# A change to a kernel

A Trainium2 kernel in raw Bass. Each change is traced through the code before it is run; then its result is given, and at the end why.

## The inputs

From the reference program:

~~~python
D_MODEL = 1024
BATCH = 1
SEQ = 256
DEPTH = 1
D_PLE = 256
RWKV_WIDTH = D_MODEL // 2
RWKV_HEAD = 64
RWKV_HEADS = RWKV_WIDTH // RWKV_HEAD
DECAY_LORA = 64
AAA_LORA = 64
GATE_LORA = 128
GN_EPS = RWKV_HEAD * 1e-5
DIFF_WIDTH = D_MODEL // 2
DIFF_HEADS = 4
DIFF_HEAD_DIM = DIFF_WIDTH // DIFF_HEADS // 2
SUBLN_EPS = 1e-5
Q_BLOCK = 128
D_FF = 4 * D_MODEL
NORM_EPS = 1e-6
RWKV_COLS = 3 * RWKV_WIDTH + DECAY_LORA + AAA_LORA + GATE_LORA
ATTN_COLS = 3 * DIFF_WIDTH
GATE_COLS = 2 * D_MODEL
IN_COLS = RWKV_COLS + ATTN_COLS + GATE_COLS
DEPTH_2 = 2
HEAD_DIM = 64
N_HEADS = D_MODEL // HEAD_DIM
D_MIX = N_HEADS * HEAD_DIM
H_A = N_HEADS // 2
H_B = N_HEADS - H_A
H_C = N_HEADS // 2
H_D = N_HEADS - H_C
D_FF_2 = 256 * ((8 * D_MODEL + 3 * 256 - 1) // (3 * 256))
FFN_RES_WEIGHT = 0.5
MOBA_BLOCK = 256
MOBA_TOPK = 3
MOBA_Q_BLOCK = 64
DILATED_BRANCHES = ((128, 1), (512, 4), (2048, 16))
ROPE_THETA = 10000.0
RMS_EPS = 1e-6
N_EVEN = (DEPTH_2 + 1) // 2
def setup_inputs(seed=0):
    out = dict(first_inputs(seed))
    for name, value in second_inputs(seed + 1).items():
        if name != "x":
            out[name + "_2"] = value
    return out
def setup_inputs(seed=0):
    import zlib
    import numpy as np
    out = dict(_drawn_inputs(seed))
    spreads = {}
    factors = {'rwkv_w2': 8.0,
     'rwkv_a0': 3.825,
     'rwkv_a2': 4.428,
     'rwkv_k_k': 7.146,
     'rwkv_k_a': 3.362,
     'rwkv_lnx_w': 3.559,
     'rwkv_lnx_b': 8.0,
     'lam_k1': 2.771,
     'lam_k2': 4.343,
     'norm_ple_g': 8.0,
     'norm_ffn1_2': 4.858,
     'norm_mix_2': 3.583,
     'g_q_b_2': 8.0,
     'g_k_b_2': 8.0,
     'b_f_2': 3.969,
     'g_q_c_2': 8.0,
     'g_k_c_2': 22.07,
     'g_q_d_2': 24.315,
     'g_k_d_2': 23.197,
     'norm_ffn2_2': 5.701}
    for name, (base, spread) in spreads.items():
        noise = np.random.default_rng([zlib.crc32(name.encode()), seed]).standard_normal(out[name].shape)
        drawn = base * np.exp(spread * noise) if base else spread * noise
        out[name] = jnp.asarray(drawn.astype(out[name].dtype))
    for name, factor in factors.items():
        out[name] = (out[name] * factor).astype(out[name].dtype)
    return out
~~~

## The kernel

This version passes the check below. Parts that the changes do not touch are left out, as marked.

~~~python
import math
from contextlib import ExitStack
import numpy as np
import concourse.bass as bass
from concourse import mybir
F = mybir.dt.float32
R = mybir.dt.float32r
ALU = mybir.AluOpType
ACT = mybir.ActivationFunctionType
AX = mybir.AxisListType
S = 256
D = 1024
EPS = 1e-6
# ... lines 14 to 18 left out
NSPL = 3
PIECE = 2048
FINE = 2
PAIRS = 4
CHUNK = 64
PART_AT = {"Q0": 0, "Q1": 512, "K0": 1024, "K1": 1536, "V0": 2048, "V1": 2560}
# ... lines 25 to 34 left out
    def deep(name, layer, kt, c0, w=1024):
# ... lines 36 to 38 left out
    def into_x(name, layer, kt, turn=0):
# ... lines 40 to 60 left out
    for layer in range(2):
# ... lines 62 to 75 left out
    at, n = {}, 0
    for name, w in COLS:
        at[name] = n
# ... lines 79 to 84 left out
    at, n = {}, 0
    for name, w in CONSTS:
        at[name] = (n, w)
# ... lines 88 to 90 left out
    at, n = const_at()
# ... lines 92 to 130 left out
    at, n = {}, 0
    for name, w in SMALL:
        at[name] = (n, w)
        n += w
    return at, n
class Sig:
    def __init__(self, sem):
        self.sem = sem
        self.n = 0
    def add(self):
        self.n += 1
        return self.n
class Named(Sig):
    def __init__(self, sem):
        Sig.__init__(self, sem)
        self.at = {}
# ... lines 147 to 158 left out
def program(nc, ws, xin, pin, colsin, constin, smallin, rowin, out):
    plan = stream_plan()
    CA, NCOL = col_at()
    KA, NK = const_at()
    SA, NS_ = small_at()
    with ExitStack() as ctx:
        def sem(name):
            return ctx.enter_context(nc.semaphore(name))
# ... lines 167 to 175 left out
        used = Sig(sem("piece_used"))
        full = [sem(f"bank_full{i}") for i in range(8)]
        free = [sem(f"bank_free{i}") for i in range(8)]
        dve_own = sem("dve_own")
        act_own = sem("act_own")
# ... lines 181 to 189 stand in the diff
        rwkv_a = Named(sem("rwkv_act"))
        rwkv_k = Named(sem("rwkv_keys"))
        rwkv_v = Named(sem("rwkv_dve"))
        eye_v = Sig(sem("with_eye"))
        diff_a = Sig(sem("diff_act"))
        diff_v = Sig(sem("diff_dve"))
        gate_a = Sig(sem("gate_act"))
        merge_v = Sig(sem("merge_dve"))
        merge_a = Sig(sem("merge_act"))
        half_a = Sig(sem("half_act"))
        ff_v = Sig(sem("ff_dve"))
        ff_a = Sig(sem("ff_act"))
# ... lines 202 to 207 stand in the diff
        qn_v = [Sig(sem(f"qk_dve{j}")) for j in range(2)]
        fg_a = Sig(sem("forget_act"))
        fg_v = Sig(sem("forget_dve"))
        head_a = Sig(sem("head_act"))
        head_v = Sig(sem("head_dve"))
# ... lines 213 to 224 left out
        X = fixed("X", [128, 2, D])
# ... lines 226 to 230 left out
        st = fixed("st", [128, 352])
# ... lines 232 to 250 left out
        def K(name, rows=128):
# ... lines 252 to 259 left out
        def cK(name, i):
            o, _ = KA[name]
# ... lines 262 to 264 left out
        rstd = [st[:, 4:5], st[:, 5:6]]
# ... lines 266 to 282 left out
        low = ar.here()
# ... lines 284 to 295 left out
        sq = ar([128, 4, S])
# ... lines 297 to 301 left out
        sw2, r2, k2, kk2 = (t.rearrange("p c (b n) -> p c b n", b=2) for t in (sw[:, :, :], rT, kT, kkb[:, :, :]))
# ... lines 303 to 313 left out
        TB = [[c_ar([128, 8, 64]) for _ in range(6)],
# ... lines 315 to 317 left out
        m1 = [TB[blk][4][:, :, :].rearrange("p (c m) n -> p c (m n)", m=2) for blk in range(2)]
        m2 = [TB[blk][5][:, :, :].rearrange("p (c m) n -> p c (m n)", m=2) for blk in range(2)]
# ... lines 320 to 373 left out
        script = []
# ... lines 375 to 386 left out
        def emit(kind, **fields):
            for eng in [k for k in fields if k in due]:
                cur[0] = max(cur[0], due[eng]) + fields.pop(eng)
                due[eng] = cur[0]
                cur[0] += HANDOVER
            fields["kind"] = kind
            script.append(fields)
            return fields
        def take(scratch=False):
# ... lines 396 to 462 left out
        def cols_step(i, j, u, k, nk, src, slot, needs, wide=False):
# ... lines 464 to 494 left out
        def wide_piece(name, layer, c, needs, begin, evac):
            piece_check(name, layer, 0, c)
            i = next_piece[0]
            yield from split(i)
            sls = []
            for u in range(2):
                yield from room(1)
                sls.append(take())
                for k in range(0, 8, FINE):
                    cols_step(i, 0, u, k, 8, "h", sls[u], needs, True)
                    if k + FINE < 8:
                        yield "pe"
                begin(sls[u], c, u)
                if u == 1:
                    piece_done(i, sls[1])
                    evac(sls[1], c, i + NSPL, sls[0])
# ... lines 511 to 522 stand in the diff
                for n, (name, layer, c, begin, evac) in enumerate(jobs):
                    assert plan[i0 + n][:5] == (name, layer, 0, 8, c)
                    for u in range(2):
                        if half == 0:
                            yield from room(1)
                            sls[n, u] = take()
                        for k in range(4 * half, 4 * half + 4, FINE):
                            cols_step(i0 + n, 0, u, k, 8, "h", sls[n, u], needs, True)
                            if k + FINE == 8:
# ... lines 532 to 549 stand in the diff
            if src == "h":
                cur[0] = max(cur[0], h_due[b, kt // 4])
            cur[0] = max(cur[0], lo_due[i])
            emit("rows", pe=3 * 0.227, i=i, b=b, c=cut, k=k, kt=kt, per=per, src=src, slot=slot, opens=opens,
                 closes=closes, uses=uses, need=unmet(need))
        def rows_mat(name, layer, kts, c, width, src, needs, evac, holds=False):
# ... lines 556 to 560 left out
            for n in range(np_):
# ... lines 562 to 564 left out
                for b in range(2):
                    for h in range(nh):
                        closes = n == np_ - 1
                        last = (b, h) == (1, nh - 1)
# ... lines 569 to 584 left out
        def rows_into_x(name, layer, kts, src, needs, evac, nm, have=None, turn=0):
# ... lines 586 to 636 left out
        xt = {(b, h): (x_in[b][h], 16) for b in range(2) for h in range(2)}
        def nothing():
            pass
        class Norm:
# ... lines 641 to 654 left out
            def low(self, b, h):
                self.v[b, h] = h_lo.add()
                emit("n_low", dve=0.7, b=b, h=h, n=self.v[b, h])
                h_due[b, h] = cur[0]
            def stat(self, b, h):
                table = not self.squares and self.table
                if not self.squares:
# ... lines 662 to 674 stand in the diff
                    self.low(0, 0)
                    emit_hi(j)
                    self.first_piece = j
                elif (b, h) == (0, 1):
                    self.part(1, 0)
                    self.low(1, 0)
                    self.stat(0, 0)
                elif (b, h) == (1, 1):
# ... lines 683 to 686 left out
                    self.low(0, 1)
                    self.last_piece = j
            def finish(self, rows=True):
                def a():
# ... lines 691 to 697 stand in the diff
                        self.diag()
                    emit_hi(self.last_piece)
                    emit_lo(self.last_piece)
# ... lines 701 to 707 stand in the diff
                give(sl)
                self.done = True
            def h_needs(self, k, b=None):
                return (h_lo.sem, self.v[1 if b is None else b, k // 4])
        class FinalNorm(Norm):
            def __init__(self, gname):
                Norm.__init__(self, gname)
                f = CA["final_norm_g"]
                emit("f_gain", a=self.g, b=cols[:, f:f + 8], v=fin_v.add())
# ... lines 717 to 726 left out
            def follow(self, b, h, j):
# ... lines 728 to 736 left out
                elif (b, h) == (1, 1):
# ... lines 738 to 741 left out
                    self.low(0, 1)
            def finish(self):
                def a():
                    self.part(1, 1)
                    self.stat(0, 1)
                    emit_hi(self.last_piece)
                    self.gain(0, 0)
                    self.low(1, 1)
# ... lines 750 to 775 stand in the diff
            cur[0] = 0.0
            for _ in gen:
                cur[0] = 0.0
        def weave(tracks, fill, pool=(), depth=0):
# ... lines 780 to 782 left out
            def begin(gen, filler=False, pooled=False, serves=False, lead=0.0):
# ... lines 784 to 797 left out
            while pool or not all(x["serves"] for x in live):
# ... lines 799 to 824 left out
                elif x["eng"] is None:
                    x["eng"] = "pe"
                    x["stuck"] = len(script) == n
            weaving[0] = False
# ... lines 829 to 835 stand in the diff
        nm.low(0, 0)
        nm.low(1, 0)
# ... lines 838 to 841 left out
        nm.low(0, 1)
        nm.low(1, 1)
        emit_hi(1)
        nm.stat(0, 0)
        nm.stat(1, 0)
# ... lines 847 to 853 stand in the diff
        emit_lo(2)
        emit("shift_prep")
# ... lines 856 to 961 left out
        def rwkv_block(blk):
# ... lines 963 to 965 left out
            def score(l, r, outs, over=None):
                yield "pe"
                yield from room(2)
                sls = [take(), take()]
# ... lines 970 to 976 left out
            def prods(*jobs):
                sls = []
# ... lines 979 to 1007 left out
            last = at_[5]
# ... lines 1009 to 1022 left out
        def rwkv_chain():
            old = None
            for blk in range(2):
# ... lines 1026 to 1028 left out
                for q in range(2):
                    w = state["own", blk]
                    if old:
                        yield "pe"
                        yield from room(2)
                        sls = [take(), take()]
# ... lines 1035 to 1060 left out
        def rwkv_out(blk):
# ... lines 1062 to 1073 left out
            sls = [take(), take()]
# ... lines 1075 to 1112 left out
        def gates():
            while ("gn_root", 1) not in state or "d_root" not in state or ("gB", 1) not in state:
                yield None
            for g in "BA":
                for half in range(2):
                    yield "act"
                    emit("gate_sig", act=1.1 + 1.3 * (gate_a.n == 0), g=g, half=half, slot=state["g" + g, half],
                         table=gate_a.n == 0, v=gate_a.add())
# ... lines 1121 to 1247 left out
        for c in range(0, 1024, 512):
            straight(cols_piece("w_proj_a", 0, c, "oa", lambda k: (rwkv_v.sem, max(rwkv_v.at["oal0"], rwkv_v.at["oal1"])), pa))
        emit("x_again", v=merge_v.n)
# ... lines 1251 to 1257 stand in the diff
        r_at = {}
        def relu_half(sl, c, u):
            r_at[c, u] = second_half("relu", sl, c, u, f_at.get(c // 128 - 4))
        def relu(sl, c, nxt, other):
            n = c // 128
            emit("relu", slot=sl, other=other, n=n, halves=(r_at[c, 0], r_at[c, 1]), v_r=ff_v.add(), v_hi=ff_a.add(), v=ff_v.add())
# ... lines 1264 to 1266 left out
        spread(wide_two([("w_ff1", 0, 0, relu_half, relu), ("w_ff1", 0, 256, relu_half, relu)], nm.h_needs), nm.finish())
        for c in range(512, 4096, 256):
            straight(wide_piece("w_ff1", 0, c, nm.h_needs, relu_half, relu))
        emit("p_split", v_hi=ple_a.add(), v=ple_v.add())
        p_v = ple_v.n
        plo_at = {}
# ... lines 1273 to 1279 stand in the diff
            emit("ple_gate", slot=sl, b=b, h=h, rstd=gate_nm.rstd, plo=plo_at[b, h], x=xt[b, h], v=ple_v.add())
            xt[b, h] = (ple_v.sem, ple_v.n)
        gate_nm = nm
        nm = FinalNorm("norm_ffn1_2")
        straight(rows_into_x("w_ple_gate", 0, 8, "h", gate_nm.h_needs, ple_gate, nm))
        def swiglu(n, layer, nm, nxt_nm):
            at_ = {}
            sig = {}
            halves = {}
            def gate_half(sl, c, u):
                halves["gate", c, u] = second_half("gate", sl, c, u, at_.get(c // 128 - 4))
            def up_half(sl, c, u):
                halves["up", c, u] = second_half("up", sl, c, u, at_.get(c // 128 - 4))
            def gate(sl, c, nxt, other):
# ... lines 1294 to 1296 left out
            def up(sl, c, nxt, other):
                m = c // 128
                emit("up", slot=sl, other=other, halves=(halves["up", c, 0], halves["up", c, 1]), j=(c // 256) % 2, m=m, sig=sig[c], v_u=ff_v.add(), v_hi=ff_a.add(), v=ff_v.add(),
# ... lines 1300 to 1302 left out
                    next_split["lo"] = nxt + 1
                    lo_due[nxt] = cur[0]
# ... lines 1305 to 1315 stand in the diff
            wn = ("w_in_ab_2", "w_in_cd_2")[layer]
            q_at, k_at, v_at, m_at = {}, {}, {}, {}
            todo = []
            over = set()
            def finish():
                for _ in range(2):
                    yield "pe"
                for f in nm.finish():
                    if f is not nothing:
                        f()
                        yield "pe"
# ... lines 1327 to 1354 left out
            def normed(part):
# ... lines 1356 to 1361 left out
                def evac(sl, b, h):
                    slots.append(sl)
                    if b == 1:
                        todo.append((slots, qk_, g, gs, n0, 0.125 if qk_ == "Q" else 1.0))
# ... lines 1366 to 1383 left out
            def vv(half):
                def evac(sl, b, h):
                    emit("vv", act=0.7, slot=sl, b=b, h=half, rstd=nm.rstd)
                    if b == 1:
                        v_at[half] = (free[sl.b], sl.n)
                return evac
            def turned(qk_, c0, scale, at):
                def evac(sl, c, nxt):
                    n = (c - c0) // 128
                    emit("qk_a", dve=0.75, slot=sl, qk=qk_, n=n, scale=scale)
                    at[n] = at[n + 1] = (free[sl.b], sl.n)
                    if nxt:
                        emit_lo(nxt)
# ... lines 1397 to 1399 left out
            def projections():
                for part in PARTS[layer]:
                    if part[0] == "V":
                        yield from rows_mat(wn, 0, 8, PART_AT[part], 512, "h", nm.h_needs, vv(int(part[1])))
                    elif layer == 0 and part[1] == "0":
                        while not nm.done:
                            yield None
                        c0, scale, at = PART_AT[part], 0.125 if part == "Q0" else 1.0, q_at if part == "Q0" else k_at
# ... lines 1408 to 1489 left out
            tracks = [finish(), norms(0, count), norms(1, count)]
            if layer == 1:
                tracks.append(forget())
# ... lines 1493 to 1502 stand in the diff
        def tensor_program(e):
            def claim(sl):
                if sl.n > 1:
                    e.wait_ge(free[sl.b], sl.n - 1)
            def read_out(sl):
                e.wait_ge(free[sl.b], sl.n)
            def half(n):
# ... lines 1510 to 1517 left out
            for s in script:
# ... lines 1519 to 1683 left out
                elif kind == "solve":
# ... lines 1685 to 1687 left out
                    m, src, rows = TB[s["blk"]][s["m"]], TB[s["blk"]][s["src"]], half(s["q"])
# ... lines 1689 to 1692 left out
                elif kind == "state":
# ... lines 1694 to 1696 left out
                    blk, rows = s["blk"], half(s["q"])
# ... lines 1698 to 1791 left out
                elif kind == "sb_z":
# ... lines 1793 to 1797 left out
                    for c0, k0, q0, q1 in ((0, 0, 0, 256), (256, 128, 128, 256)):
                        for p, z in enumerate(s["slots"]):
                            rows = slice(64 * p, 64 * p + 64)
# ... lines 1801 to 1812 left out
                elif kind == "soft":
# ... lines 1814 to 1820 left out
                    for q, (a0, a1) in enumerate(((0, 128), (128, 384))):
                        for p, z in enumerate(s["slots"]):
                            rows = slice(64 * p, 64 * p + 64)
# ... lines 1824 to 1853 left out
        def scalar_program(e):
            own = [0]
            def ready(sl):
                e.wait_ge(full[sl.b], sl.f)
            def read_out(sl):
                e.wait_ge(free[sl.b], sl.n)
            def after_own():
                own[0] += 1
                e.wait_ge(act_own, own[0])
            for s in script:
                kind = s["kind"]
                sl = s.get("slot")
                if kind == "hi":
# ... lines 1867 to 1870 left out
                    e.copy(hi[j % NSPL][:, :], raw[j % NRAW][:, :]).then_inc(hi_ready, 1)
# ... lines 1872 to 1875 left out
                elif kind == "n_stat":
# ... lines 1877 to 1882 left out
                    if s["v"] > 1:
                        e.wait_ge(x_squared.sem, s["v"] - 1)
                    if s["scaled"]:
                        e.wait_ge(fin_a.sem, s["scaled"])
# ... lines 1887 to 1898 stand in the diff
                    e.wait_ge(fin_v.sem, s["v"])
                    if s["v_a"] > 1:
                        e.wait_ge(fin_a.sem, s["v_a"] - 1)
# ... lines 1902 to 1919 stand in the diff
                    read_out(sl)
                    c, u_ = s["c"] // 128, ub[s["i"]]
                    e.activation(C[:, c, :], u_[:, 0, 1:S + 1], ACT.Copy, scale=st[:, 128 + c:129 + c])
                    e.activation(C[:, c + 1, :], u_[:, 1, 1:S + 1], ACT.Copy,
                                 scale=st[:, 129 + c:130 + c]).then_inc(c_part.sem, 1)
# ... lines 1925 to 1939 left out
                elif kind == "mid_exp":
                    e.preload_act_table_set(LN_EXP)
                    e.wait_ge(rwkv_v.sem, rwkv_v.at["mid"])
                    e.activation(emid, mid2, ACT.Exp, scale=-GAMMA).then_inc(rwkv_a.sem, 1)
                elif kind == "decay_exp":
                    e.wait_ge(rwkv_v.sem, rwkv_v.at["cx"])
                    e.activation(EP[:, :, :, :], cum[:, :, :, :], ACT.Exp, scale=-GAMMA).then_inc(rwkv_a.sem, 1)
                    e.activation(sw[:, :, :], sw[:, :, :], ACT.Exp, scale=-GAMMA).then_inc(rwkv_a.sem, 1)
                    e.wait_ge(rwkv_a.sem, rwkv_a.at["ep"])
                    e.activation(cum[:, :, :, :], cum[:, :, :, :], ACT.Exp, scale=GAMMA).then_inc(rwkv_a.sem, 1)
# ... lines 1950 to 1958 left out
                elif kind == "kk_root":
                    for x in s["slots"]:
                        read_out(x)
                    e.activation(sq[:, :, :], sq[:, :, :], ACT.Ln, scale=float(2 ** 30)).then_inc(act_own, 1)
                    after_own()
                    e.activation(sq[:, :, :], sq[:, :, :], ACT.Exp, scale=-0.5, bias=lnsh).then_inc(rwkv_k.sem, 1)
# ... lines 1965 to 1984 left out
                elif kind == "solve_out":
                    rows = slice(64 * s["q"], 64 * s["q"] + 64)
                    ready(sl)
                    e.copy(TB[s["blk"]][s["dst"]][rows, :, :], b8(sl)[rows, :, :]).then_inc(free[sl.b], 1)
# ... lines 1989 to 2043 left out
                    e.wait_ge(rstd_ready.sem, s["rstd"])
# ... lines 2045 to 2060 left out
                    e.copy(half_to[s["to"]][s["j"]][:, s["u"], :], b2(sl)[:, 1, :]).then_inc(half_a.sem, 1)
# ... lines 2062 to 2073 left out
                    e.wait_ge(rstd_ready.sem, s["rstd"])
# ... lines 2075 to 2085 left out
                    e.wait_ge(rstd_ready.sem, s["rstd"])
# ... lines 2087 to 2101 left out
                elif kind == "vv":
                    e.wait_ge(rstd_ready.sem, s["rstd"])
                    ready(sl)
                    e.activation(VV[:, s["b"], 512 * s["h"]:512 * s["h"] + 512], banks[sl.b][:, :], ACT.Copy,
                                 scale=rstd[s["b"]]).then_inc(free[sl.b], 1)
# ... lines 2107 to 2128 left out
                elif kind == "sb_exp":
                    ET = ETb[s["i"]]
                    read_out(sl)
                    e.activation(ET[:, :, :], ET[:, :, :], ACT.Exp).then_inc(head_a.sem, 1)
# ... lines 2133 to 2148 left out
        def vector_program(e):
            own = [0]
            def ready(sl):
                e.wait_ge(full[sl.b], sl.f)
            def read_out(sl):
                e.wait_ge(free[sl.b], sl.n)
            def after_own():
                own[0] += 1
                e.wait_ge(dve_own, own[0])
            def newton(y, m, t, to):
                e.tensor_tensor(t, y, y, ALU.mult).then_inc(dve_own, 1)
                after_own()
                e.tensor_tensor(t, t, m, ALU.mult).then_inc(dve_own, 1)
                after_own()
                e.tensor_scalar(t, t, -0.5, 1.5, ALU.mult, ALU.add).then_inc(dve_own, 1)
                after_own()
                return e.tensor_tensor(to, y, t, ALU.mult)
# ... lines 2166 to 2170 left out
            def add_halves(s, to):
                kind, j = s["kind"], s.get("j", s.get("n", 0) // 2 % 2)
                for u, x in enumerate((s["other"], s["slot"])):
                    e.wait_ge(half_a.sem, s["halves"][u])
                    e.tensor_tensor(to[:, u, :], b2(x)[:, 0, :], half_to[kind][j][:, u, :], ALU.add).then_inc(free[x.b], 1)
# ... lines 2176 to 2182 left out
            for s in script:
# ... lines 2184 to 2187 left out
                elif kind == "n_part":
                    b, h, n = s["b"], s["h"], s["n"]
                    g = s["g"][:, 4 * h:4 * h + 4].rearrange("p (k o) -> p k o", o=1)
                    if n > 2:
                        e.wait_ge(h_lo.sem, n - 2)
                    ready(sl)
                    e.tensor_tensor(n4[n % 2], b4(sl), bc(g, 2, 128), ALU.mult).then_inc(free[sl.b], 1)
                elif kind == "n_low":
                    b, h, n = s["b"], s["h"], s["n"]
                    hh = HH[:, 4 * h:4 * h + 4, 128 * b:128 * b + 128]
# ... lines 2198 to 2216 stand in the diff
                elif kind == "n_rows":
                    ready(sl)
                    e.tensor_copy(RB[:, :], banks[sl.b][:, 0:256]).then_inc(free[sl.b], 1)
                    read_out(sl)
                elif kind == "f_gain":
                    e.tensor_tensor(st[:, 150:158], s["a"], s["b"], ALU.mult).then_inc(fin_v.sem, 1)
                    e.wait_ge(fin_v.sem, s["v"])
                elif kind == "f_scale":
                    o = slice(512 * s["h"], 512 * s["h"] + 512)
                    e.wait_ge(s["turned"][0], s["turned"][1])
# ... lines 2227 to 2262 stand in the diff
                    o_ = CA["rwkv_mu"]
                    kk0, ka0 = CA["rwkv_k_k"], CA["rwkv_k_a"]
# ... lines 2265 to 2269 left out
                    e.tensor_scalar(st[:, 146:150], cols[:, ka0:ka0 + 4], -1.0, 1.0, ALU.mult, ALU.add).then_inc(dve_own, 1)
# ... lines 2271 to 2281 left out
                elif kind == "scan":
# ... lines 2283 to 2288 left out
                    t.then_inc(dve_own, 1)
# ... lines 2290 to 2296 left out
                elif kind == "kk_max":
                    u = s["u"]
                    ready(sl)
                    e.tensor_scalar(sq[:, 2 * u:2 * u + 2, :], b2(sl), 1e-24, None, ALU.max).then_inc(free[sl.b], 1)
                elif kind == "kk_norm":
                    e.wait_ge(rwkv_k.sem, rwkv_k.at["rn"])
                    e.tensor_tensor(kkb[:, :, :], kkb[:, :, :], sq[:, :, :], ALU.mult).then_inc(rwkv_v.sem, 1)
                elif kind == "alpha_beta":
                    e.wait_ge(rwkv_v.sem, rwkv_v.at["kk"])
                    e.wait_ge(rwkv_a.sem, rwkv_a.at["in"])
                    e.tensor_tensor(AR[:, :, :, 0, :], kk2, sw2, ALU.mult).then_inc(dve_own, 1)
# ... lines 2308 to 2319 left out
                elif kind == "rho":
                    e.wait_ge(c_ready.sem, 5)
                    e.wait_ge(rwkv_a.sem, max(rwkv_a.at["ep"], rwkv_a.at["emid"]))
                    e.tensor_tensor(AR[:, :, :, 1, :], r2, EP[:, :, :, :], ALU.mult).then_inc(rwkv_v.sem, 1)
# ... lines 2324 to 2361 left out
                elif kind == "from_out":
                    rows = slice(64 * s["q"], 64 * s["q"] + 64)
# ... lines 2364 to 2426 left out
                    e.wait_ge(diff_a.sem, s["v_a"])
# ... lines 2428 to 2551 left out
                    e.scalar_tensor_tensor(dst, b2(sl), s["scale"], RB2, ALU.mult, ALU.mult).then_inc(free[sl.b], 1)
# ... lines 2553 to 2556 left out
                    e.wait_ge(qn_a[j].sem, s["v_a"])
# ... lines 2558 to 2561 left out
                elif kind == "qn_scale":
# ... lines 2563 to 2565 left out
                    e.wait_ge(qn_a[j].sem, s["v_a"])
                    newton(sy, ss, sz, sr).then_inc(dve_own, 1)
                    after_own()
                    for b, x in enumerate(s["slots"]):
                        root = sr[:, 8 * b:8 * b + 8].rearrange("p (h o) -> p h o", o=1)
# ... lines 2571 to 2573 left out
                elif kind == "qn_rope":
# ... lines 2575 to 2583 left out
                    else:
                        e.tensor_tensor(z4[:, :, :, 0:32], q4[:, :, :, 32:64], tab(gs[:, :, 0:32]), ALU.mult)
                        e.tensor_tensor(z4[:, :, :, 32:64], q4[:, :, :, 0:32], tab(gs[:, :, 32:64]),
                                        ALU.mult).then_inc(dve_own, 1)
                        after_own()
                        e.tensor_tensor(q4, q4, tab(g[:, :, :]), ALU.mult).then_inc(dve_own, 1)
                        after_own()
                        e.tensor_tensor(q4, q4, z4, ALU.add).then_inc(qn_v[j].sem, 1)
                elif kind == "fg_w":
                    e.wait_ge(fg_a.sem, s["v_a"])
# ... lines 2594 to 2600 left out
                elif kind == "fg_sum":
                    z, x = cf[:, 0, :], cf[:, 1, :]
                    e.wait_ge(fg_a.sem, s["v_a"])
                    e.scalar_tensor_tensor(z, z, 0.0, x, ALU.min, ALU.subtract).then_inc(dve_own, 1)
                    after_own()
                    e.tensor_tensor_scan(x, bc(K("ones128", 8)[:, 0:1], 1, 256), z, 0.0, ALU.mult,
                                         ALU.add).then_inc(dve_own, 1)
                    after_own()
                    e.tensor_scalar(z, x, -1.0, None, ALU.mult).then_inc(fg_v.sem, 1)
                elif kind == "sb_keep":
                    E, ET = Eb[s["i"]], ETb[s["i"]]
                    e.wait_ge(head_a.sem, s["z"])
                    e.scalar_tensor_tensor(E[:, :, :], ET[:, :, :], 0.0, E[:, :, :], ALU.max, ALU.add).then_inc(dve_own, 1)
# ... lines 2614 to 2635 left out
                elif kind == "soft_div":
                    E, sc = Eb[s["i"]], st[:, 48 + 16 * s["i"]:64 + 16 * s["i"]]
                    e.wait_ge(head_a.sem, s["e"])
                    e.reciprocal(sc[:, 12:16], sc[:, 8:12]).then_inc(dve_own, 1)
# ... lines 2640 to 2642 left out
                        t = e.tensor_scalar(E[:, p, 128:384], E[:, p, 128:384], sc[:, 13 + 2 * p:14 + 2 * p], None, ALU.mult)
                    t.then_inc(head_v.sem, 1)
                elif kind == "o_lo":
# ... lines 2646 to 2651 stand in the diff
                    i = j % NRAW
                    e.wait_ge(lo_ready, j + 1)
                    e.dma_start(raw[i][:, :], ws[j + NRAW]).then_inc(raw_in[i], 16)
            e.dma_start(cols[:, :], colsin).then_inc(first_in, 16)
            e.dma_start(ident, constin[:, 0:128]).then_inc(first_in, 16)
            def load_x(b, h):
                o = slice(512 * h, 512 * h + 512)
                e.dma_start(X[:, b, o], xin[:, b, o]).then_inc(x_in[b][h], 16)
            for b in range(2):
                load_x(b, 0)
            for s in script:
# ... lines 2663 to 2685 left out
                elif kind == "store":
                    for n, (from_, v) in enumerate(s["x"]):
                        o = slice(512 * (n % 2), 512 * (n % 2) + 512)
                        e.wait_ge(from_, v)
                        e.dma_start(out[:, n // 2, o], X[:, n // 2, o]).then_inc(out_done, 16)
                    e.wait_ge(out_done, 64)
        block = ctx.enter_context(nc.Block())
        @block.sync
        def _(e):
            sync_program(e)
        @block.scalar
        def _(e):
            scalar_program(e)
# ... lines 2699 to 2704 stand in the diff
def kernel(**inputs):
    import concourse.bacc as bacc
# ... lines 2707 to 2710 left out
    for i, (name, layer, k0, nk, c0, w) in enumerate(plan):
# ... lines 2712 to 2749 left out
~~~

## The check

Each version is built for the chip and then run in the instruction-level simulator with its race detector on. The run must end, and the outputs must be finite and agree with the reference within bounds. A version can fail by a data race, a semaphore race, a deadlock, NaN or inf, wrong values, a read of memory that it has not written, or a refusal by the build. The simulator fills memory that was never written with NaN and refuses most reads of bytes that still belong to an earlier tile.

## Change 1, to the kernel above

~~~diff
--- before.py
+++ after.py
@@ -181,9 +181,9 @@
         h_hi = Sig(sem("h_hi"))
         h_lo = Sig(sem("h_lo"))
         x_squared = Sig(sem("x_squared"))
-        mean_ready = Sig(sem("mean_ready"))
-        root_ready = Sig(sem("root_ready"))
+        pool_own = sem("pool_own")
         rstd_ready = Sig(sem("rstd_ready"))
+        factors = Sig(sem("token_factors"))
         diag_ready = Sig(sem("diag_ready"))
         c_part = Sig(sem("c_part"))
         c_ready = Sig(sem("c_ready"))
@@ -202,6 +202,7 @@
         ple_a = Sig(sem("ple_act"))
         ple_v = Sig(sem("ple_dve"))
         fin_v = Sig(sem("final_dve"))
+        fin_p = Sig(sem("final_pool"))
         fin_a = Sig(sem("final_act"))
         tab_ready = Sig(sem("rope_tables"))
         qn_a = [Sig(sem(f"qk_act{j}")) for j in range(2)]
@@ -511,12 +512,12 @@
                     for sl in sls:
                         give(sl)
                 yield "pe"
-        def wide_two(jobs, needs, third=None):
+        def wide_two(jobs, needs, ahead=(), rows=None):
             i0 = next_piece[0]
             sls = {}
             def out(n):
                 evac = jobs[n][4]
-                evac(sls[n, 1], jobs[n][2], 0 if third else i0 + n + NSPL, sls[n, 0])
+                evac(sls[n, 1], jobs[n][2], 0 if ahead else i0 + n + NSPL, sls[n, 0])
                 for u in range(2):
                     give(sls[n, u])
             for half in range(2):
@@ -532,18 +533,24 @@
                                 begin(sls[n, u], c, u)
                                 if u == 1:
                                     piece_done(i0 + n, sls[n, 1])
-                                    if third:
+                                    if ahead:
                                         emit_lo(i0 + n + NSPL)
                             yield "pe"
-                        if (half, n, u) == (1, 1, 0) and not third:
+                        if (half, n, u) == (1, 1, 0) and not ahead:
                             out(0)
-            if third:
-                name, layer, c, begin, evac = third
+            if ahead:
                 late = []
+                name, layer, c, begin, evac = ahead[0]
                 yield from wide_piece(name, layer, c, needs, begin, lambda *args: late.append(args))
+                name, layer, c, begin, up_evac = ahead[1]
+                last = wide_piece(name, layer, c, needs, begin, up_evac)
+                for _ in range(0, 8, FINE):
+                    yield next(last)
+                rows()
                 out(0)
                 out(1)
                 evac(*late[0])
+                yield from last
             else:
                 out(1)
         def rows_part(i, b, h, k, kt, per, cut, src, slot, need, opens, closes, uses):
@@ -662,13 +669,11 @@
                     self.scratch = take(scratch=True)
                 emit("n_stat", act=0.8, b=b, h=h, x=xt[b, h], table=table, slot=self.scratch, v=x_squared.add(), scaled=0)
                 self.squares.append(x_squared.n)
-            def mean(self):
-                self.at_mean = mean_ready.add()
-                emit("n_mean", dve=0.4, sq=self.squares[-1], slot=self.scratch, v=self.at_mean)
+            def root(self):
                 give(self.scratch)
-            def root(self):
                 self.rstd = rstd_ready.add()
-                emit("n_root", act=0.6, dve=0.8, v_mean=self.at_mean, v_root=root_ready.add(), v=self.rstd)
+                emit("n_root", sq=self.squares[-1], slot=self.scratch, v=self.rstd)
+                factors.add()
             def follow(self, b, h, j):
                 if (b, h) == (1, 0):
                     self.part(0, 0)
@@ -691,7 +696,6 @@
                     self.part(1, 1)
                     self.stat(1, 1)
                     self.low(1, 1)
-                    self.mean()
                 def b():
                     self.root()
                     if rows:
@@ -701,7 +705,7 @@
                 return [a, b, nothing, nothing, nothing, self.rows] if rows else [a, b]
             def diag(self):
                 self.at_diag = diag_ready.add()
-                emit("n_diag", dve=0.6, v=self.rstd)
+                emit("n_diag", dve=0.6, v=self.rstd, low=h_lo.n)
             def rows(self):
                 sl = take()
                 emit("n_rows", pe=0.5, dve=0.45, slot=sl, v_diag=self.at_diag)
@@ -750,26 +754,25 @@
                     self.stat(1, 1)
                     self.gain(1, 0)
                     emit_lo(self.last_piece)
+                def b():
                     self.gain(0, 1)
                     self.gain(1, 1)
-                    emit("f_table")
-                    self.first_root()
-                return [a] + [nothing] * 5 + [self.second_root, self.diag] + [nothing] * 3 + [self.rows, self.move]
-            def first_root(self):
+                    self.roots()
+                    self.diag()
+                return [a] + [nothing] * 5 + [b]
+            def roots(self):
                 give(self.scratch)
-                s = emit("f_root", sq=self.squares[-1], slot=self.scratch, v_a=fin_a.n)
-                s["m1"], s["r1"], s["y1"], s["m2"] = fin_v.add(), fin_a.add(), fin_v.add(), fin_v.add()
-                self.scale, self.second = s["y1"], s["m2"]
-            def second_root(self):
                 self.rstd = rstd_ready.add()
-                emit("f_end", m2=self.second, r2=fin_a.add(), v=self.rstd)
+                self.scale = emit("f_roots", sq=self.squares[-1], slot=self.scratch, v_a=fin_a.n, y1=fin_p.add(),
+                                  v=self.rstd)["y1"]
+                factors.add()
             def move(self):
                 s = emit("f_move", y1=self.scale, x=[fin_a.add() for b in range(2)])
                 for b in range(2):
                     xt[b, 0] = xt[b, 1] = (fin_a.sem, s["x"][b])
         def x_add(factor):
             def evac(sl, b, h):
-                emit("x_add", dve=0.7, slot=sl, b=b, h=h, factor=factor[b], x=xt[b, h])
+                emit("x_add", dve=0.7, slot=sl, b=b, h=h, factor=factor[b], at=factors.n, x=xt[b, h])
                 xt[b, h] = (free[sl.b], sl.n)
             return evac
         def straight(gen):
@@ -829,7 +832,7 @@
             emit_wanted()
         for j in range(NRAW):
             emit("raw", j=j)
-        emit("f_table")
+        emit("table")
         nm = Norm("norm_mix_g", table=False)
         nm.part(0, 0)
         nm.part(1, 0)
@@ -847,7 +850,6 @@
         emit_lo(1)
         nm.stat(0, 1)
         nm.stat(1, 1)
-        nm.mean()
         nm.root()
         nm.diag()
         emit_hi(2)
@@ -1251,7 +1253,7 @@
         for b in range(2):
             for h in range(2):
                 xt[b, h] = (x_in[b][h], 32)
-        nm = Norm("norm_mlp_g")
+        nm = Norm("norm_mlp_g", table=False)
         straight(rows_into_x("w_out", 0, 8, "m", lambda k, b: (merge_v.sem, 2 * (k // 2) + 2), x_add((1.0, 1.0)), nm))
         emit("tail_in", x=xt[0, 0])
         f_at = {}
@@ -1273,7 +1275,7 @@
         def ple(sl, b, h):
             emit("ple", slot=sl, b=b, h=h)
             plo_at[b, h] = sl
-        nm = Norm("norm_ple_g")
+        nm = Norm("norm_ple_g", table=False)
         straight(rows_into_x("w_ff2", 0, 32, "s", lambda k, b: (ff_v.sem, f_at[k]), x_add(by_square), nm))
         spread(rows_mat("w_ple", 0, 2, 0, 1024, "p", lambda k, b: (ple_v.sem, p_v), ple), nm.finish(False))
         def ple_gate(sl, b, h):
@@ -1305,11 +1307,14 @@
             wg, wu = f"ffn{n}_w_gate_2", f"ffn{n}_w_up_2"
             ahead = (n, layer) == (1, 0)
             spread(wide_two([(wg, layer, 0, gate_half, gate), (wu, layer, 0, up_half, up)], nm.h_needs,
-                            (wg, layer, 256, gate_half, gate) if ahead else None), nm.finish())
+                            [(wg, layer, 256, gate_half, gate), (wu, layer, 256, up_half, up)] if ahead else (), nm.rows),
+                   nm.finish())
+            if ahead:
+                nm.move()
             for c in range(256, 2816, 256):
                 if not ahead or c > 256:
                     straight(wide_piece(wg, layer, c, nm.h_needs, gate_half, gate))
-                straight(wide_piece(wu, layer, c, nm.h_needs, up_half, up))
+                    straight(wide_piece(wu, layer, c, nm.h_needs, up_half, up))
             straight(rows_into_x(f"ffn{n}_w_down_2", layer, 22, "a", lambda k, b: (ff_v.sem, at_[k]), x_add(by_half),
                                  nxt_nm))
         def attention(layer, nm, nxt_nm):
@@ -1493,10 +1498,10 @@
             weave(tracks, [projections()], [heads((m + 4 * layer) % 8) for m in range(8)], PAIRS)
             state.pop("forget", None)
         for layer in range(2):
-            n1, n2 = Norm("norm_mix_2", 8 * layer), Norm("norm_ffn2_2", 8 * layer)
+            n1, n2 = Norm("norm_mix_2", 8 * layer), Norm("norm_ffn2_2", 8 * layer, table=False)
             swiglu(1, layer, nm, n1)
             attention(layer, n1, n2)
-            nm = Norm("norm_ffn1_2", 8 * layer + 8) if layer == 0 else None
+            nm = Norm("norm_ffn1_2", 8 * layer + 8, table=False) if layer == 0 else None
             swiglu(2, layer, n2, nm)
         emit("store", x=[xt[b, h] for b in range(2) for h in range(2)])
         assert next_piece[0] == len(plan)
@@ -1887,12 +1892,7 @@
                     i = 2 * b + h
                     e.activation(banks[sl.b][:, :], X[:, b, 512 * h:512 * h + 512], ACT.Square,
                                  accum_out=st[:, i:i + 1]).then_inc(x_squared.sem, 1)
-                elif kind == "n_root":
-                    e.wait_ge(mean_ready.sem, s["v_mean"])
-                    e.activation(st[:, 6:8], st[:, 2:4], ACT.Ln).then_inc(act_own, 1)
-                    after_own()
-                    e.activation(st[:, 6:8], st[:, 6:8], ACT.Exp, scale=-0.5).then_inc(root_ready.sem, 1)
-                elif kind == "f_table":
+                elif kind == "table":
                     e.preload_act_table_set(LN_EXP)
                 elif kind == "f_scale":
                     b, h = s["b"], s["h"]
@@ -1902,18 +1902,8 @@
                     i = 160 + 2 * b + h
                     e.activation(banks[sl.b][:, :], X[:, b, 512 * h:512 * h + 512], ACT.Square,
                                  accum_out=st[:, i:i + 1]).then_inc(fin_a.sem, 1)
-                elif kind == "f_root":
-                    e.wait_ge(fin_v.sem, s["m1"])
-                    e.activation(st[:, 6:8], st[:, 168:170], ACT.Ln).then_inc(act_own, 1)
-                    after_own()
-                    e.activation(st[:, 6:8], st[:, 6:8], ACT.Exp, scale=-0.5).then_inc(fin_a.sem, 1)
-                elif kind == "f_end":
-                    e.wait_ge(fin_v.sem, s["m2"])
-                    e.activation(st[:, 6:8], st[:, 170:172], ACT.Ln).then_inc(act_own, 1)
-                    after_own()
-                    e.activation(st[:, 6:8], st[:, 6:8], ACT.Exp, scale=-0.5).then_inc(fin_a.sem, 1)
                 elif kind == "f_move":
-                    e.wait_ge(fin_v.sem, s["y1"])
+                    e.wait_ge(fin_p.sem, s["y1"])
                     for b in range(2):
                         e.activation(X[:, b, :], X[:, b, :], ACT.Copy, scale=st[:, 164 + b:165 + b]).then_inc(fin_a.sem, 1)
                 elif kind == "shift_old":
@@ -2198,19 +2188,8 @@
                     hl = HL[:, 4 * h:4 * h + 4, 128 * b:128 * b + 128]
                     e.wait_ge(h_hi.sem, n)
                     e.tensor_tensor(hl, n4[n % 2], hh.bitcast(F), ALU.subtract).then_inc(h_lo.sem, 1)
-                elif kind == "n_mean":
-                    s2 = st[:, 0:4].rearrange("p (b h) -> p b h", b=2)
-                    e.wait_ge(x_squared.sem, s["sq"])
-                    e.tensor_reduce(st[:, 10:12], s2, AX.X, ALU.add).then_inc(free[sl.b], 1)
-                    read_out(sl)
-                    e.tensor_scalar(st[:, 2:4], st[:, 10:12], 1.0 / D, EPS, ALU.mult, ALU.add).then_inc(mean_ready.sem, 1)
-                elif kind == "n_root":
-                    e.wait_ge(root_ready.sem, s["v_root"])
-                    newton(st[:, 6:8], st[:, 2:4], st[:, 8:10], st[:, 4:6]).then_inc(rstd_ready.sem, 1)
-                    e.wait_ge(rstd_ready.sem, s["v"])
-                    e.tensor_scalar(st[:, 12:14], st[:, 4:6], 0.5, None, ALU.mult)
-                    e.tensor_tensor(st[:, 14:16], st[:, 4:6], st[:, 4:6], ALU.mult)
                 elif kind == "n_diag":
+                    e.wait_ge(h_lo.sem, s["low"])
                     e.wait_ge(rstd_ready.sem, s["v"])
                     e.tensor_scalar(dg[:, 0, :], ident, rstd[0], None, ALU.mult)
                     e.tensor_scalar(dg[:, 1, :], ident, rstd[1], None, ALU.mult).then_inc(diag_ready.sem, 1)
@@ -2227,36 +2206,11 @@
                     e.wait_ge(x_squared.sem, s["sq"])
                     e.wait_ge(row_in, 16)
                     e.tensor_tensor(X[:, s["b"], o], X[:, s["b"], o], frow[:, o], ALU.mult).then_inc(fin_v.sem, 1)
-                elif kind == "f_root":
-                    y1, y2, m, n, u = (st[:, i:i + 2] for i in (164, 166, 168, 170, 172))
-                    e.wait_ge(x_squared.sem, s["sq"])
-                    e.tensor_reduce(m, st[:, 0:4].rearrange("p (b h) -> p b h", b=2), AX.X, ALU.add).then_inc(dve_own, 1)
-                    after_own()
-                    e.tensor_scalar(m, m, 1.0 / D, EPS, ALU.mult, ALU.add).then_inc(fin_v.sem, 1)
-                    e.wait_ge(fin_a.sem, s["r1"])
-                    newton(st[:, 6:8], m, u, y1).then_inc(fin_v.sem, 1)
-                    e.wait_ge(fin_a.sem, s["v_a"])
-                    e.tensor_reduce(n, st[:, 160:164].rearrange("p (b h) -> p b h", b=2), AX.X,
-                                    ALU.add).then_inc(free[sl.b], 1)
-                    read_out(sl)
-                    e.tensor_scalar(n, n, 1.0 / D, None, ALU.mult).then_inc(dve_own, 1)
-                    after_own()
-                    for _ in range(2):
-                        e.tensor_tensor(n, n, y1, ALU.mult).then_inc(dve_own, 1)
-                        after_own()
-                    e.tensor_scalar(n, n, EPS, None, ALU.add).then_inc(fin_v.sem, 1)
-                elif kind == "f_end":
-                    y1, y2, n, u = (st[:, i:i + 2] for i in (164, 166, 170, 172))
-                    e.wait_ge(fin_a.sem, s["r2"])
-                    newton(st[:, 6:8], n, u, y2).then_inc(dve_own, 1)
-                    after_own()
-                    e.tensor_tensor(st[:, 4:6], y1, y2, ALU.mult).then_inc(rstd_ready.sem, 1)
-                    e.wait_ge(rstd_ready.sem, s["v"])
-                    e.tensor_scalar(st[:, 12:14], st[:, 4:6], 0.5, None, ALU.mult)
                 elif kind == "x_add":
                     b, h = s["b"], s["h"]
                     xb = X[:, b, 512 * h:512 * h + 512]
                     e.wait_ge(s["x"][0], s["x"][1])
+                    e.wait_ge(factors.sem, s["at"])
                     ready(sl)
                     e.scalar_tensor_tensor(xb, banks[sl.b][:, :], s["factor"], xb, ALU.mult, ALU.add).then_inc(free[sl.b], 1)
                 elif kind == "shift_prep":
@@ -2646,6 +2600,53 @@
                     e.wait_ge(head_a.sem, s["v_hi"])
                     e.tensor_tensor(amL[:, s["m"], :], banks[sl.b][:, 0:256], amH[:, s["m"], :].bitcast(F),
                                     ALU.subtract).then_inc(free[sl.b], 1)
+        def gpsimd_program(e):
+            own = [0]
+            def after_own(t):
+                t.then_inc(pool_own, 1)
+                own[0] += 1
+                e.wait_ge(pool_own, own[0])
+            def rsqrt(m, y, t, to):
+                after_own(e.tensor_tensor(y, m, st[:, 16:18], ALU.pow))
+                after_own(e.tensor_tensor(t, y, y, ALU.mult))
+                after_own(e.tensor_tensor(t, t, m, ALU.mult))
+                after_own(e.tensor_scalar(t, t, -0.5, 1.5, ALU.mult, ALU.add))
+                return e.tensor_tensor(to, y, t, ALU.mult)
+            def halves(c):
+                s2 = st[:, c:c + 4].rearrange("p (b h) -> p b h", b=2)
+                return s2[:, :, 0], s2[:, :, 1]
+            after_own(e.memset(st[:, 16:18], -0.5))
+            for s in script:
+                kind = s["kind"]
+                sl = s.get("slot")
+                if kind == "n_root":
+                    m = st[:, 10:12]
+                    e.wait_ge(x_squared.sem, s["sq"])
+                    e.tensor_tensor(m, *halves(0), ALU.add).then_inc(free[sl.b], 1)
+                    e.wait_ge(free[sl.b], sl.n)
+                    after_own(e.tensor_scalar(m, m, 1.0 / D, EPS, ALU.mult, ALU.add))
+                    rsqrt(m, st[:, 6:8], st[:, 8:10], st[:, 4:6]).then_inc(rstd_ready.sem, 1)
+                    e.wait_ge(rstd_ready.sem, s["v"])
+                    e.tensor_scalar(st[:, 12:14], st[:, 4:6], 0.5, None, ALU.mult)
+                    e.tensor_tensor(st[:, 14:16], st[:, 4:6], st[:, 4:6], ALU.mult).then_inc(factors.sem, 1)
+                elif kind == "f_roots":
+                    y1, y2, m, n, u = (st[:, i:i + 2] for i in (164, 166, 168, 170, 172))
+                    e.wait_ge(x_squared.sem, s["sq"])
+                    after_own(e.tensor_tensor(m, *halves(0), ALU.add))
+                    after_own(e.tensor_scalar(m, m, 1.0 / D, EPS, ALU.mult, ALU.add))
+                    rsqrt(m, st[:, 6:8], u, y1).then_inc(fin_p.sem, 1)
+                    e.wait_ge(fin_p.sem, s["y1"])
+                    e.wait_ge(fin_a.sem, s["v_a"])
+                    e.tensor_tensor(n, *halves(160), ALU.add).then_inc(free[sl.b], 1)
+                    e.wait_ge(free[sl.b], sl.n)
+                    after_own(e.tensor_scalar(n, n, 1.0 / D, None, ALU.mult))
+                    for _ in range(2):
+                        after_own(e.tensor_tensor(n, n, y1, ALU.mult))
+                    after_own(e.tensor_scalar(n, n, EPS, None, ALU.add))
+                    after_own(rsqrt(n, st[:, 6:8], u, y2))
+                    e.tensor_tensor(st[:, 4:6], y1, y2, ALU.mult).then_inc(rstd_ready.sem, 1)
+                    e.wait_ge(rstd_ready.sem, s["v"])
+                    e.tensor_scalar(st[:, 12:14], st[:, 4:6], 0.5, None, ALU.mult).then_inc(factors.sem, 1)
         def sync_program(e):
             def next_raw(j):
                 if j + NRAW < len(plan):
@@ -2699,6 +2700,9 @@
         @block.vector
         def _(e):
             vector_program(e)
+        @block.gpsimd
+        def _(e):
+            gpsimd_program(e)
         @block.tensor
         def _(e):
             tensor_program(e)
~~~

### Trace

1. Hunks in order.
 - Semaphores: `mean_ready` and `root_ready` go; `pool_own`, `factors` and `fin_p` come, a net gain of one.
 - `wide_two`: `third` becomes `ahead` (two jobs) plus `rows`. One up piece is opened before `rows()` and finished after the evacuations.
 - `Norm`: `mean()` goes; `root()` gives the scratch bank and emits `n_root`, now run on GpSimd. `n_diag` gains `low=h_lo.n`.
 - `FinalNorm`: the last two gains move into `b`, and `f_root`/`f_end` become one Pool `f_roots`. `rows` and `move` leave the `finish` list.
 - `x_add` gains a wait on `factors`. Several norms get `table=False`; `f_table` becomes `table`.
 - `swiglu`: two jobs ahead, `nm.move()` after the spread, and c = 256 skipped for both weights when ahead.
 - ScalarE and VectorE lose their root code. A GpSimd program writes `st` columns 4:6, 6:18 and 164:174.

2. Are the Pool operands legal? All lie in `st`, allocated by `fixed("st", [128, 352])` beside `X`, with the PSUM tiles kept in `banks`. The Trainium skill's PSUM page says GpSimd cannot touch PSUM; Pool only increments `free[sl.b]` and reads or writes no bank. `halves(0)` gives columns 0,2 and 1,3, two [128,2] operands, matching `m = st[:, 10:12]`. The exponent columns 16:18 are written by `memset(..., -0.5)` followed by a wait before the loop. No printed line uses 16:18 elsewhere; the omitted lines cannot be checked. Whether Pool accepts `ALU.pow` the Trainium skill does not say, so a small build risk stays.

3. Is the Pool chain ordered with itself? `after_own` waits on `pool_own` after each step, with counts 1, 2, 3. The final product in `n_root` increments `rstd_ready` and is waited for before 12:14 is computed. The 12:14 write has no increment, but the next instruction, on the same partitions, increments `factors`. Each core handles its own 16 partitions in order, and completion needs all eight cores, so that increment covers both writes. The two share no output columns.

4. Arithmetic: m = (s0+s1)/1024 + 1e-6, y = m^-0.5, then y·(1.5 − 0.5·m·y²), as `newton` did. In `f_roots`, n is scaled, multiplied twice by y1, then gets EPS; `st[4:6]` = y1·y2. This matches the removed code. `f_end` never filled 14:16, and neither does `f_roots`; the users after that norm take `by_half`, columns 12:14.

5. Removed waits on VectorE: `n_mean` waited on `x_squared`, which kept later writes of X behind ScalarE's squares. Can `x_add` now overwrite X too early? It waits `factors.sem >= s["at"]`; Pool reaches that only after `x_squared >= sq`. Closed. Another VectorE writer, `f_scale`, has its own `e.wait_ge(x_squared.sem, s["sq"])`. The `ple_gate` work follows ScalarE's `rstd_ready` wait, though its body is left out.

6. Can Pool overwrite `st[4:6]` or 12:16 while old readers run? The next `n_root` waits for four squares, each of which waits for its `x=xt[b, h]`, hence for `x_add` at (0,0) to (1,1). Those follow every use of the old rstd, and any readers of 12:16 are among them. Conversely, the next squares write columns 0:4 only after `x_add`, which waited on `factors`. For `FinalNorm` the x values come from `ple_v`; that path follows `rstd_ready`, incremented after Pool read 0:4. Both directions hold.

7. `n_diag` waits `h_lo >= h_lo.n`. All those increments come from `n_low` entries emitted earlier on VectorE itself, so it cannot block. It reads rstd after `rstd_ready >= v`.

8. `f_move`: `fin_p >= y1` no longer implies the gains, as `fin_v` did. Could ScalarE scale X before the gain has landed? The ScalarE half of each `f_scale`, earlier on that queue, has `e.wait_ge(fin_v.sem, s["v"])`, and all four precede `move()` in the script. ScalarE's last read of X precedes the scaling write in the script. X is then passed on with `fin_a` values, raised by ScalarE alone. With the root increments gone, `fin_a.add()` is dropped at the same places, so the counts agree.

9. The scratch bank: its last writers are squares on ScalarE. Pool waits `x_squared`, and for the final norm also `fin_a >= v_a`, before incrementing `free`. The waits on `sl.n` follow the single increment. `b` is the seventh entry of the list and depends on no later PE work.

10. `wide_two` ahead, piece by piece: four banks hold gate 0 and up 0. The gate c = 256 piece takes two more and gives them back while its evacuation is only collected in `late`. Then `next(last)` runs four times: yields after k = 0, 2 and 4, plus the one closing u = 0, so one more bank is taken. `rows()` takes another: 4 + 2 + 1 + 1 = 8.
 Could the up slot or the rows slot land on a gate bank? Then PE would wait for an evacuation needing the row factors that PE makes later, a deadlock. The two unheld banks were released earlier than gate's, and an oldest-first `take` chooses them. The body of `take` is left out, so the choice is not proved; the count fits the eight banks exactly.

11. Is the split for the fourth piece present? At the ends of pieces i0 and i0+1, `emit_lo(i0 + n + NSPL)` emits i0+3 and i0+4. The up piece is i0+3, so its low part is emitted before its columns. The plan order gate 0, up 0, gate 256, up 256 is unchanged, and the loop skips both at 256, so no piece runs twice.

12. Evacuation order: `rows()`, `out(0)`, `out(1)`, gate 256, then the rest of up. `sig[256]` and both `halves` entries exist before `up` at 256 is emitted. The early half copy uses `half_to["up"][1]`, while c = 0 uses index 0. No clash appears.

13. Activation tables: the roots no longer use `Ln` or `Exp` on ScalarE, so `table=False` removes only the preload for them. Square needs no particular set by the skill's account that cheap functions are in every set, though it names relu and copy rather than Square. `norm_mix_2`, ahead of attention, keeps its preload.

14. No fault follows from the printed lines. The riskiest new access is VectorE's write of X in `x_add` against ScalarE's squares, closed by `e.wait_ge(factors.sem, s["at"])`. What remains open is the bank choice of `take`, which could give a deadlock, and the acceptance of `pow` on Pool. The forecast is a pass.

Verdict before the run: it passes the check (chance of passing: 77 in 100).

### Result

The version passed the check.

## Why change 1 passed

A near version failed with a semaphore race:

~~~text
SemaphoreRace: Pool (I-5741) increments semaphore 156:final_dve from 3 to 4 and is not ordered after Activation (I-1332)'s wait for it >= 3, which can be met by DVE (I-3810) (incremented it to 3) and also by this update: on hardware the wait may pass after either.
~~~

From that version to this one:

~~~diff
--- before.py
+++ after.py
@@ -203,4 +203,5 @@
         ple_v = Sig(sem("ple_dve"))
         fin_v = Sig(sem("final_dve"))
+        fin_p = Sig(sem("final_pool"))
         fin_a = Sig(sem("final_act"))
         tab_ready = Sig(sem("rope_tables"))
@@ -763,5 +764,5 @@
                 give(self.scratch)
                 self.rstd = rstd_ready.add()
-                self.scale = emit("f_roots", sq=self.squares[-1], slot=self.scratch, v_a=fin_a.n, y1=fin_v.add(),
+                self.scale = emit("f_roots", sq=self.squares[-1], slot=self.scratch, v_a=fin_a.n, y1=fin_p.add(),
                                   v=self.rstd)["y1"]
                 factors.add()
@@ -1903,5 +1904,5 @@
                                  accum_out=st[:, i:i + 1]).then_inc(fin_a.sem, 1)
                 elif kind == "f_move":
-                    e.wait_ge(fin_v.sem, s["y1"])
+                    e.wait_ge(fin_p.sem, s["y1"])
                     for b in range(2):
                         e.activation(X[:, b, :], X[:, b, :], ACT.Copy, scale=st[:, 164 + b:165 + b]).then_inc(fin_a.sem, 1)
@@ -2634,6 +2635,6 @@
                     after_own(e.tensor_tensor(m, *halves(0), ALU.add))
                     after_own(e.tensor_scalar(m, m, 1.0 / D, EPS, ALU.mult, ALU.add))
-                    rsqrt(m, st[:, 6:8], u, y1).then_inc(fin_v.sem, 1)
-                    e.wait_ge(fin_v.sem, s["y1"])
+                    rsqrt(m, st[:, 6:8], u, y1).then_inc(fin_p.sem, 1)
+                    e.wait_ge(fin_p.sem, s["y1"])
                     e.wait_ge(fin_a.sem, s["v_a"])
                     e.tensor_tensor(n, *halves(160), ALU.add).then_inc(free[sl.b], 1)
~~~

The likeliest place to break was the final norm's first root, which moved from VectorE to GpSimd. The old VectorE `f_root` raised `fin_v` in that engine's own order, behind the gains. The new Pool `f_roots` first waits only `x_squared >= s["sq"]`, which does not cover the gains.

`a()` emits `self.stat(1, 1)` and then `self.gain(1, 0)`. Once the last square has met Pool's wait, nothing orders Pool after ScalarE's later wait for that gain. Counting `f_gain` as 1 and the first two gains as 2 and 3, that wait is `fin_v >= 3`; the gain's value is inferred, since its emit is not printed.

The near version let Pool raise `fin_v`. Its message fits: Pool takes `final_dve` from 3 to 4, unordered after Activation's wait for `>= 3`, which DVE's increment or Pool's can meet. Had Pool's come first, ScalarE could have squared X before the gain landed (not run).

This version gives Pool its own `fin_p`: `rsqrt(m, st[:, 6:8], u, y1).then_inc(fin_p.sem, 1)`, with `f_move` waiting on it. `fin_v` is then raised only by VectorE in the printed lines. The rule, that a wait must not be meetable by one increment and also, in its place, by another that is not ordered after the wait, comes from the message. `f_move` still follows the gains because ScalarE's own `f_scale` waits precede it.

The trace in hindsight. Step 8 came nearest: it saw that `fin_p` no longer implies the gains and closed the write of X through ScalarE's earlier waits. It did not ask why Pool needs a semaphore apart from `fin_v`, which is the real risk. Step 14 instead named `x_add` against the squares, which is a sound check of another place.

The run settles for the simulator that `ALU.pow` on Pool is accepted and that the bank choice in step 10 gives no deadlock. Step 10 rested on the left-out body of `take`, step 2 on unprinted uses of columns 16:18, and step 5 on the left-out body of `ple_gate`. The chip's own behaviour with `pow` is not run.

To carry over. When work that increments a shared semaphore moves to another engine, check that its increment is ordered after every lower increment of that semaphore, or after the waits that those increments are meant to meet; the old engine's queue order may have been the only thing that kept it behind the lower increments.
